# A change to a kernel

A Trainium2 kernel in Tile. Each change is traced through the code before it is run; then its result is given, and at the end why.

## The inputs

From the reference program:

~~~python
D_MODEL = 1024
BATCH = 1
SEQ = 512
DEPTH = 1
GRID_W = 64
CTX_LEN = 256
D_MIX = D_MODEL
RET_HEADS = 4
RET_WIDTH = D_MIX // 2
RET_DK = RET_WIDTH // RET_HEADS
RET_DV = RET_WIDTH // RET_HEADS
GLA_HEADS = 4
GLA_WIDTH = D_MIX - RET_WIDTH
GLA_DV = GLA_WIDTH // GLA_HEADS
GLA_DK = GLA_DV // 2
GLA_RANK = 16
GLA_GATE_NORM = 16.0
CHUNK = 64
ROPE_BASE = 10000.0
N_KEYS = 128
N_EXPERTS = N_KEYS * N_KEYS
PEER_HEADS = 8
PEER_TOPK = 16
PEER_DQ = 256
PEER_BLOCK = 128
N_MOD = 6
EPS = 1e-6
IN_SIZES = (RET_WIDTH, RET_WIDTH, RET_WIDTH, RET_WIDTH,
            GLA_HEADS * GLA_DK, GLA_HEADS * GLA_DK, GLA_WIDTH, GLA_WIDTH,
            GLA_RANK, GLA_RANK)
IN_COLS = sum(IN_SIZES)
F32 = jnp.float32
PLE_DIM = 256
D_MIX_2 = D_MODEL
CONV_WIDTH = D_MIX_2 // 2
CONV_HEADS = 8
POOL_WIDTH = D_MIX_2 - CONV_WIDTH
POOL_WINDOWS = (2, 4, 8, 16)
POOL_GROUP = POOL_WIDTH // len(POOL_WINDOWS)
IN_PROJ_WIDTH = 3 * CONV_WIDTH + POOL_WIDTH
CONV_K = 3
PEER_QDIM = 256
def setup_inputs(seed=0):
    out = dict(first_inputs(seed))
    for name, value in second_inputs(seed + 1).items():
        if name != "x":
            out[name + "_2"] = value
    return out
def setup_inputs(seed=0):
    import zlib
    import numpy as np
    out = dict(_drawn_inputs(seed))
    spreads = {}
    factors = {'norm1_w': 2.829,
     'gla_gk_bias_f': 3.721,
     'gla_gk_bias_b': 3.542,
     'g_ple_2': 7.811,
     'norm2_w': 2.708}
    for name, (base, spread) in spreads.items():
        noise = np.random.default_rng([zlib.crc32(name.encode()), seed]).standard_normal(out[name].shape)
        drawn = base * np.exp(spread * noise) if base else spread * noise
        out[name] = __import__('jax').numpy.asarray(drawn.astype(out[name].dtype))
    for name, factor in factors.items():
        out[name] = (out[name] * factor).astype(out[name].dtype)
    return out
~~~

## The kernel

This version passes the check below. Parts that the changes do not touch are left out, as marked.

~~~python
import math
from contextlib import ExitStack
import numpy as np
import concourse.bass as bass
import concourse.tile as tile
from concourse import mybir
from concourse._compat import with_exitstack
F32 = mybir.dt.float32
F32R = mybir.dt.float32r
I32 = mybir.dt.int32
U32 = mybir.dt.uint32
U8 = mybir.dt.uint8
F16 = mybir.dt.float16
BF = mybir.dt.bfloat16
AF = mybir.ActivationFunctionType
OP = mybir.AluOpType
AX = mybir.AxisListType
P = 128
T = 512
D = 1024
NT = 4
KK = 8
EPS = 1e-6
NEG = -3.0e38
COLS = {}
_o = 0
for _n, _w in (("norm1", 8), ("norm2", 8), ("bmod", 48), ("gmix", 8), ("gffn", 8), ("gple", 8),
               ("pscale", 4), ("conv", 12), ("decay", 8)):
    COLS[_n] = (_o, _o + _w)
    _o += _w
NCOLS = _o
NC54 = 54
N_KEYS = 128
ND = 384
GC = 16
NCH = ND // GC
RING = 35
RB = 6
SG = 32
JG = 8
NS0 = 2
NSP = 20
FG = 1.0
FR = 0.5
LJ = 2
EA = 6
J0 = 4
UW = 2.5
ORD = (2, 0, 1)
LH = 3
XC = (10, 11)
GS = 3
WSC = 32768.0
RECTS = ((0, 0, 1, 16), (16, 1, 1, 8), (24, 2, 2, 5), (34, 4, 4, 3), (46, 8, 8, 1))
ROW0 = [float(o + i * nb) for o, _, na, nb in RECTS for i in range(na)]
ORDER = mybir.DependencyInfo(mybir.DependencyClass.NoSync, mybir.DependencyReason.DATA)
def f32(ap):
    return ap.bitcast(F32)
@with_exitstack
def kernel_body(ctx: ExitStack, tc: tile.TileContext, A, out, dbg=None):
    nc = tc.nc
    dbg = dbg or {}
    def dump(name, ap):
        if name in dbg:
            nc.sync.dma_start(dbg[name], ap)
    def mkpool(st, name, **kw):
        return st.enter_context(tc.tile_pool(name=name, bufs=1, reuse_waits="tile", **kw))
    const = mkpool(ctx, "const")
    hpool = mkpool(ctx, "hpool")
    wraw = ctx.enter_context(tc.tile_pool(name="wraw", bufs=4))
    whl = ctx.enter_context(tc.tile_pool(name="whl", bufs=3))
    small = ctx.enter_context(tc.tile_pool(name="small", bufs=4))
    psum = ctx.enter_context(tc.tile_pool(name="psum", bufs=6, space=bass.MemoryType.PSUM))
    psumd = ctx.enter_context(tc.tile_pool(name="psumd", bufs=2, space=bass.MemoryType.PSUM))
    def bank(name="bk"):
        return psum.tile([P, 512], F32, name=name, tag="bk")
    def dbank(name="dnb"):
        return psumd.tile([P, 512], F32, name=name, tag="dnb")
    def hpair(name):
        return tuple(hpool.tile([P, KK, T], F32R, name=f"{name}{n}", tag=f"h{n}") for n in ("hi", "lo"))
    def cload(name, shape, dt=F32, src=None):
        t = const.tile(shape, dt, name=f"c_{name}", tag=f"c_{name}")
        nc.sync.dma_start(t, A[name] if src is None else src)
        return t
    def brow(name, pool, tag=None, row=0):
        t = pool.tile([P, D], F32, name=f"row_{name}_{row}", tag=tag or f"row_{name}_{row}")
        a = A[name]
        nc.sync.dma_start(t, bass.AP(tensor=a.tensor, offset=a.offset + row * D, ap=[[0, P], [1, D]]))
        return t
    ident = cload("ident", [P, P])
    cols = cload("cols", [P, NCOLS])
    iof = cload("iota128", [P, P])
    iota2 = const.tile([P, P, 2], F16, name="iota2")
    nc.vector.tensor_copy(iota2, iof.unsqueeze(2).to_broadcast([P, P, 2]))
    zero16 = const.tile([P, P], BF, name="zero16")
    nc.vector.memset(zero16, 0.0)
    def col(name, i=None):
        a, b = COLS[name]
        return cols[:, a:b] if i is None else cols[:, a + i:a + i + 1]
    mhalf = const.tile([P, 1], F32, name="mhalf")
    nc.vector.memset(mhalf, -0.5)
    const.tile([P, 8], F32, name="skew0")
    def split_to(hi, lo, src, gp=False):
        nc.scalar.copy(hi, src)
        (nc.gpsimd if gp else nc.vector).tensor_tensor(lo, src, f32(hi), OP.subtract)
    def split(raw, gp=False):
        hi = whl.tile([P, D], F32R, name="whi", tag="whi")
        lo = whl.tile([P, D], F32R, name="wlo", tag="wlo")
        split_to(hi, lo, raw, gp)
        return hi, lo
    def piece(src):
        raw = wraw.tile([P, D], F32, name="raw", tag="raw")
        nc.sync.dma_start(raw, src)
        return raw
    def stream(srcs):
        srcs = list(srcs)
        nxt = split(piece(srcs[0]))
        for i in range(len(srcs)):
            cur = nxt
            if i + 1 < len(srcs):
                nxt = split(piece(srcs[i + 1]))
            yield cur
    def mm3(o, lt, rt, start, stop):
        nc.tensor.matmul(o, lt[0], rt[0], start=start, stop=False)
        nc.tensor.matmul(o, lt[0], rt[1], start=False, stop=False)
        nc.tensor.matmul(o, lt[1], rt[0], start=False, stop=stop)
    def proj_t(o, w, ht, n0, n1):
        hi, lo = w
        for k in range(KK):
            mm3(o, (hi[:, k * P:(k + 1) * P], lo[:, k * P:(k + 1) * P]),
                (ht[0][:, k, n0:n1], ht[1][:, k, n0:n1]), k == 0, k == KK - 1)
    def hs(ht, k, t):
        return ht[0][:, k, t * P:(t + 1) * P], ht[1][:, k, t * P:(t + 1) * P]
    def proj_n(ws, outs):
        for q in range(4):
            hi, lo = next(ws)
            for o, ht, t in outs:
                for s in range(2):
                    k = 2 * q + s
                    mm3(o, hs(ht, k, t), (hi[:, s * 512:(s + 1) * 512], lo[:, s * 512:(s + 1) * 512]),
                        k == 0, k == KK - 1)
    def rstd(src, scr):
        ss = small.tile([P, 1], F32, name="ss", tag="ss")
        nc.scalar.activation(scr, src, AF.Square, accum_out=ss)
        nc.vector.tensor_scalar(ss, ss, 1.0 / D, EPS, OP.mult, OP.add)
        r = small.tile([P, 1], F32, name="rs", tag="rs")
        nc.gpsimd.tensor_tensor(r, ss, mhalf, OP.pow)
        return r
    def norm_rows(src, pool):
        xn = pool.tile([P, D], F32, name="xn", tag="xn", bufs=NT)
        r = rstd(src, xn)
        nc.vector.tensor_scalar(xn, src, r, None, OP.mult)
        return xn
    def to_t(xs, acol, bcol, ht, pool):
        n = len(xs) * P
        for k in range(KK):
            b = bank("tp")
            for i, x in enumerate(xs):
                nc.tensor.transpose(b[:, i * P:(i + 1) * P], x[:, k * P:(k + 1) * P], ident)
# ... lines 160 to 163 left out
            else:
                h = pool.tile([P, 512], F32, name="hev", tag="hev", bufs=2)
# ... lines 166 to 168 left out
    def to_tile(x, t, ht):
        ts = slice(t * P, (t + 1) * P)
        for g in range(2):
            b = dbank("tt")
            for i in range(4):
                k = 4 * g + i
                nc.tensor.transpose(b[:, i * P:(i + 1) * P], x[:, k * P:(k + 1) * P], ident)
            hi, lo = (h[:, 4 * g:4 * g + 4, ts] for h in ht)
            v = b.rearrange("p (k t) -> p k t", k=4)
            nc.scalar.copy(hi, v)
            nc.vector.tensor_tensor(lo, v, f32(hi), OP.subtract)
    res_n = [0]
    res_st = [None]
    def ctx_resid():
        res_n[0] += 1
        res_st[0] = ExitStack()
        pl = res_st[0].enter_context(tc.tile_pool(name=f"resid{res_n[0]}", bufs=1, side="right", reuse_waits="tile"))
        return pl.tile([P, NT, D], F32, name=f"xres{res_n[0]}")
    def spill(x, name):
        d = tc.dram_tile([P, NT, D], F32, name=name)
        nc.sync.dma_start(d, x)
        res_st[0].close()
        return d
    rows = []
    def rows_of(colaps, pool):
        n = len(colaps) * 8
        cs = pool.tile([P, n], F32, name="rcols")
        for i, c in enumerate(colaps):
            nc.vector.tensor_copy(cs[:, 8 * i:8 * i + 8], c)
        b = dbank("rowb")
        nc.tensor.transpose(b[0:n, 0:P], cs, ident)
        rs = pool.tile([n, P], F32, name="rrows")
        nc.scalar.copy(rs, b[0:n, 0:P])
        d = tc.dram_tile([len(colaps), D], F32, name="drows")
        nc.sync.dma_start(d.rearrange("a (k p) -> (a k) p", p=P), rs)
        rows.append(d)
    def row_of(i, pool, name):
        t = pool.tile([P, D], F32, name=name, tag=name)
        nc.sync.dma_start(t, rows[0][i:i + 1, :].to_broadcast([P, D]))
        return t
    def peer(ht, xnat, wq, keys, down, dnT, up, act_fn, xsp, gi, tag, prep):
        G = tc.dram_tile([NCH, P, N_KEYS, GC], F32, name=f"G{tag}")
        with ExitStack() as es:
            pool = lambda n, st=es: st.enter_context(tc.tile_pool(name=f"{n}{tag}", bufs=1, reuse_waits="tile"))
            keep = pool("keep")
            ids = keep.tile([P, 128], I32, name="ids")
            wts = keep.tile([P, 128], F32, name="wts")
            ast = ExitStack()
            acts = ast.enter_context(tc.tile_pool(name=f"acts{tag}", bufs=1, side="right", reuse_waits="tile"))
# ... lines 218 to 224 left out
            NA = N_KEYS - RB
            def slot(j):
                if j >= NA:
                    return actb.tile([P, ND], F32, name=f"actb{j}")
                return acts.tile([P, ND], F32, name="actv", tag="actv", bufs=RING)
            def down_j(j, gpl):
                w = split(piece(A[dnT][j]), gp=gpl)
                b = dbank()
                proj_t(b[:, :ND], w, ht, 0, ND)
                a = slot(j)
                nc.scalar.activation(a, b[:, :ND], act_fn)
                return a
            lo_on = [False]
            def early():
                for j in range(NA - NSP, NA):
                    nc.sync.dma_start(aspill[j - NA + NSP], down_j(j, lo_on[0]))
                    yield
                for j in list(range(NA, N_KEYS)) + list(range(RING)):
                    ring[j] = down_j(j, lo_on[0])
                    yield
            ev = early()
            credit = [0.0]
            def fill(n, gpl=False):
                lo_on[0] = gpl
                credit[0] += n
                while credit[0] >= 1.0:
                    credit[0] -= 1.0
                    next(ev, None)
            V = rp.tile([P, NT, 2, 8, 16], F32, name="V", tag="V")
            IX = rp.tile([P, NT, 2, 8, 16], U32, name="IX", tag="IX")
            def topk(hp, kt, qt):
                h, half = divmod(hp, 2)
                sb = bank()
                for t in range(NT):
                    nc.tensor.matmul(sb[:, t * P:(t + 1) * P], qt[:, t * P:(t + 1) * P], kt, start=True, stop=True)
                sc = r1.tile([P, T], F32, name="sc", tag="sc", bufs=2)
                nc.scalar.copy(sc, sb)
                s2 = r1.tile([P, T], F32, name="s2", tag="s2", bufs=1)
# ... lines 263 to 277 left out
            for hp in range(17):
                if hp < 16:
                    kt = r1.tile([P, P], F32, name="kt", tag="kt", bufs=3)
                    nc.sync.dma_start(kt, A[keys][hp])
                    b = bank()
                    proj_t(b, next(ws), ht, 0, T)
                    qt = r1.tile([P, T], F32, name="qt", tag="qt", bufs=2)
# ... lines 285 to 292 left out
            def tree(M, o):
                for n in (1, 2, 4):
                    nc.vector.tensor_tensor(M[:, 0:16:2 * n], M[:, 0:16:2 * n], M[:, n:16:2 * n], OP.add)
                nc.vector.tensor_tensor(o, M[:, 0], M[:, 8], OP.add)
            def route(t, box):
                IB = r2.tile([P, 2, 16, 8], BF, name="IB", tag="IB")
                DI = r2.tile([P, 2, 15, 8], BF, name="DI", tag="DI")
                nc.vector.tensor_copy(IB.rearrange("p s k h -> p s h k"), IX[:, t])
                nc.vector.tensor_tensor(DI, IB[:, :, 1:16], IB[:, :, 0:15], OP.subtract)
                C = r2.tile([P, 8, NC54], F32, name="C", tag="C")
# ... lines 303 to 308 left out
                TS = r2.tile([P, 8, 16], F32, name="TS", tag="TS")
                PX = r2.tile([P, 8, 16], U32, name="PX", tag="PX")
                C2 = r2.tile([P, 8, NC54], F32, name="C2", tag="C2")
# ... lines 312 to 325 left out
                PK = r2.tile([P, 128], BF, name="PK", tag="PK")
                nc.vector.tensor_copy(PK.rearrange("p (k h) -> p h k", h=8), PX)
                WX = r2.tile([P, 8, 16], F32, name="WX", tag="WX")
# ... lines 329 to 331 left out
                GE = r2.tile([P, 15, 128], BF, name="GE", tag="GE")
                MA = r2.tile([P, 16, 128], BF, name="MA", tag="MA")
                MB = r2.tile([P, 16, 128], BF, name="MB", tag="MB")
                i1 = r2.tile([P, 128], F32, name="i1", tag="i1")
                i2 = r2.tile([P, 128], F32, name="i2", tag="i2")
                st = r2.tile([P, 128], BF, name="st", tag="st")
# ... lines 338 to 360 left out
                sm = r2.tile([P, 8], F32, name="sm", tag="sm")
                nc.vector.tensor_reduce(sm, WX, AX.X, OP.add)
                nc.vector.reciprocal(sm, sm)
                W = wts if t == NT - 1 else r2.tile([P, 128], F32, name="W", tag="W")
# ... lines 365 to 368 left out
                if t == NT - 1:
                    t1 = r2.tile([P, 2, 128], F32, name="t1", tag="t1")
# ... lines 371 to 375 left out
                yield
                b = bank()
                for n, src in enumerate((i1, i2, W)):
                    nc.tensor.transpose(b[:, n * P:(n + 1) * P], src, ident)
                tt = r2.tile([P, 4, P], F16, name="tt", tag="tt", bufs=2)
# ... lines 381 to 384 left out
            idu = keep.tile([P, 128], I32, name="idu")
            def gen(t, tt, side):
                for c in range(P // GC):
                    stg = gp.tile([P, N_KEYS, GC], F32, name="stg", tag="stg", bufs=2)
                    for q in range(GC // 8):
# ... lines 390 to 393 left out
                        oh = [gp.tile([P, 4, P, 2], F16, name=f"oh{n}", tag=f"oh{n}", bufs=2) for n in range(4)]
# ... lines 395 to 399 left out
                        for g in range(2):
                            b = bank()
                            for i in range(4):
                                for s in range(2):
# ... lines 404 to 411 left out
            def act_j(j):
                if j < NA - NSP:
                    ring[j] = down_j(j, False)
                else:
                    a = slot(j)
                    nc.sync.dma_start(a, aspill[j - NA + NSP])
                    ring[j] = a
            boxes = [[] for _ in range(NT)]
# ... lines 420 to 431 left out
            def gather(tab, ix, s, nm):
                g = lp.tile([P, D], F32, name=nm, tag="rows", bufs=4)
                nc.gpsimd.indirect_dma_start(out=g, out_offset=None, in_=tab,
                                             in_offset=bass.IndirectOffsetOnAxis(ap=ix[:, s:s + 1], axis=0))
                return g
            lp.tile([P, 8], F32, name="skew")
            acc = [lp.tile([P, D], F32, name=f"acc{i}") for i in range(2)]
            dots = lp.tile([P, 128], F32, name="dots")
            cf = lp.tile([P, 128], F32, name="cf")
            def sparse_ops():
                for s0 in range(0, 128, SG):
                    for s in range(s0, s0 + SG):
                        g = gather(A[down], ids, s, "gd")
                        scr = lp.tile([P, D], F32, name="dscr", tag="dscr")
# ... lines 446 to 459 left out
            for _ in range(NS0):
                next(sp)
            ob = {t: [bank(f"ob{t}{f}") for f in range(2)] for t in ORD}
            def ups(t, j, wh, wl, uh, ul):
                ts = slice(t * P, (t + 1) * P)
                for lh, r in ((wh, uh), (wh, ul), (wl, uh)):
                    for f in range(2):
                        nc.tensor.matmul(ob[t][f], lh[:, ts], r[:, f * 512:(f + 1) * 512],
                                         start=j == 0 and r is uh and lh is wh,
                                         stop=j == N_KEYS - 1 and lh is wl)
            last = []
            def finish(t):
                for f in range(2):
                    cs = slice(f * 512, (f + 1) * 512)
                    o = acc[0][:, cs] if t == NT - 1 else ob[t][f]
                    if gi is not None:
                        tmp = fq.tile([P, 512], F32, name="ftmp", tag="ftmp", bufs=2)
                        nc.vector.tensor_tensor(tmp, o, grow[:, cs], OP.mult)
                        o = tmp
                    nc.vector.tensor_tensor(xo[:, t, cs], xo[:, t, cs], o, OP.add)
                fin(t)
            gt = None
            for j in range(N_KEYS):
                if j == NA:
                    for _ in sp:
                        pass
                    ast.close()
                    xo = ctx_resid()
                    for t in (NT - 1,) + ORD:
                        nc.sync.dma_start(xo[:, t, :], xsp[:, t, :])
                    fqs = ExitStack()
                    fq = fqs.enter_context(tc.tile_pool(name=f"fq{tag}", bufs=1, side="right", reuse_waits="tile"))
                    if gi is not None:
                        grow = row_of(gi, fq, "grow")
                    fin = prep(xo, fq, lp)
                    nc.vector.tensor_tensor(acc[0], acc[0], acc[1], OP.add)
                    finish(NT - 1)
                if j % JG == 0:
                    gt = lp.tile([P, NCH, JG, GC], F32, name="gt", tag="gt", bufs=2)
                    nc.sync.dma_start(gt, G[:, :, j:j + JG, :].rearrange("c i j t -> i c j t"))
                a = ring.pop(j)
                wv = lp.tile([P, NCH, GC], F32, name="wv", tag="wv", bufs=2)
                pace = nc.vector.tensor_tensor(wv, a.rearrange("p (c t) -> p c t", t=GC), gt[:, :, j % JG, :], OP.mult)
                wv = wv.rearrange("p c t -> p (c t)")
                wh = lp.tile([P, ND], F32R, name="wvh", tag="wvh", bufs=max(2, LJ))
                wl = lp.tile([P, ND], F32R, name="wvl", tag="wvl", bufs=max(2, LJ))
                nc.scalar.copy(wh, wv)
                nc.vector.tensor_tensor(wl, wv, f32(wh), OP.subtract)
                uh, ul = split(piece(A[up][j]))
                if j < N_KEYS - LJ:
                    for t in ORD:
                        ups(t, j, wh, wl, uh, ul)
                else:
                    last.append((j, wh, wl, uh, ul))
                if j + RING < NA:
                    act_j(j + RING)
                unit = lambda n: UW * n - (UW - 1) * max(0, n - (NA - RING - NSP))
                done = max(0, unit(j + 1) - unit(J0)) * (256 - NS0) / (unit(N_KEYS - EA) - unit(J0))
                while nsp[0] < min(256, NS0 + done):
                    o = next(sp, None)
                    nsp[0] += 1
                    if o is not None:
                        tc.add_manual_dep(o.ins, pace.ins.name, ORDER, reason="pace")
            for t in ORD:
                for v in last:
                    ups(t, *v)
                finish(t)
            return xo, fqs
    mc = ExitStack()
    mcp = mkpool(mc, "mc")
    MC = mcp.tile([P, 16, 2], F32, name="MC")
    MX = mcp.tile([P, 32], F32, name="MX")
    a1 = mcp.tile([P, 2, 8], F32, name="a1")
    a2col = mcp.tile([P, 8], F32, name="a2col")
    bm0 = COLS["bmod"][0]
    hx = hpair("hx")
    m1 = ExitStack()
    f1 = mkpool(m1, "f1")
    hcs = ExitStack()
    hcp = mkpool(hcs, "hcp")
    hcp.tile([P, 8], F32, name="skewc")
    hc = tuple(hcp.tile([P, KK, 256], F32R, name=f"hc{n}") for n in ("hi", "lo"))
    f1t = lambda n, w=T: f1.tile([P, w], F32, name=n)
    Rk = [f1t(f"rk{h}", 768) for h in range(4)]
    Rq = [f1t(f"rq{h}") for h in range(4)]
    f1.tile([P, 8], F32, name="skewk")
    wgk = f1.tile([P, 3, D], F32R, name="wgk", tag="RV")
    Y = [None] * 4 + [f1t(f"y{h}") for h in range(4, 8)]
    ones = f1t("ones", P)
    epsc = f1t("epsc", 1)
    lg = f1t("lg", 16)
    cos, sin = f1t("cos"), f1t("sin")
    with ExitStack() as es:
        fs = mkpool(es, "fs")
        fs.tile([P, 16], F32, name="skews")
        cT = fs.tile([P, 8, 2], F32, name="cT")
        nc.sync.dma_start(cT, A["cT"])
        nc.scalar.activation(cT, cT, AF.Silu)
        c4 = fs.tile([P, 8, 4], F32R, name="c4")
        split_to(c4[:, :, 0:2], c4[:, :, 2:4], cT)
        xsrc = [A["x"][i * P:(i + 1) * P, :] for i in range(NT)] + [A["ctx"][i * P:(i + 1) * P, :] for i in range(2)]
        xin = [fs.tile([P, D], F32, name=f"xin{i}") for i in range(6)]
        xT = fs.tile([P, KK, 768], F32, name="xT")
        def norm_in(i):
            scr = fs.tile([P, D], BF, name="sqs", tag="sqs", bufs=1)
            r = rstd(xin[i], scr)
            nc.vector.tensor_scalar(xin[i], xin[i], r, None, OP.mult)
        def tr_in(k, i0, i1, b, cp):
            for i in range(i0, i1):
                nc.tensor.transpose(b[:, (i - i0) * P:(i - i0 + 1) * P], xin[i][:, k * P:(k + 1) * P], ident)
            cp(xT[:, k, i0 * P:i1 * P], b[:, :(i1 - i0) * P])
        for i in range(NT):
            nc.sync.dma_start(xin[i], xsrc[i])
        early = [tuple(fs.tile([P, D], F32R, name=f"wlr{n}") for n in "hl"),
                 tuple(wgk[:, n, :] for n in range(2))]
        eb = [dbank("elr"), dbank("egk")]
        for n in range(16):
            g, r = divmod(n, 4)
            hf, kk = divmod(r, 2)
            if r == 0:
                mbk = bank("mbk")
            w = split(piece(A["w_modN"][n]))
            for k4 in range(4):
                for i in range(2):
                    nc.tensor.matmul(mbk[0:4, hf * 256:(hf + 1) * 256], c4[:, 4 * kk + k4, :],
                                     w[i][:, k4 * 256:(k4 + 1) * 256],
                                     start=r == 0 and k4 == 0 and i == 0, stop=r == 3 and k4 == 3 and i == 1)
            if n < NT:
                norm_in(n)
            if n in XC:
                i = NT + XC.index(n)
                nc.sync.dma_start(xin[i], xsrc[i])
            if n in (2, 3):
                i = n - 2
                split_to(early[i][0], early[i][1], piece(A["w_inT"][i]))
            if r < 3:
                continue
            for k in (2 * g, 2 * g + 1):
                tr_in(k, 0, NT, bank("tp"), nc.scalar.copy)
            mrow = fs.tile([4, 512], F32, name="mrow", tag="mrow", bufs=2)
            nc.scalar.copy(mrow, mbk[0:4, :])
            mb = bank("mcb")
            for i in range(4):
                nc.tensor.transpose(mb[:, 4 * i:4 * i + 4], mrow[:, i * P:(i + 1) * P], ident[0:4, 0:4])
            mcl = fs.tile([P, 4, 2], F32, name="mcl", tag="mcl", bufs=2)
            mv = mb[:, 0:16].rearrange("p (n c) -> p n c", c=4)
            gk = slice(2 * g, 2 * g + 2)
            nc.scalar.copy(mcl, mv[:, :, 2:4])
            nc.vector.tensor_tensor(mcl, mv[:, :, 0:2], mcl, OP.add)
            nc.vector.tensor_tensor(MC.rearrange("p (h n) c -> p h n c", h=2)[:, :, gk, :],
                                    mcl.rearrange("p (h n) c -> p h n c", h=2),
                                    cols[:, bm0:bm0 + 16].rearrange("p (h n) -> p h n", h=2)[:, :, gk].unsqueeze(3)
                                    .to_broadcast([P, 2, 2, 2]), OP.add)
            nc.vector.scalar_tensor_tensor(a1[:, :, gk], MC[:, 8 + 2 * g:10 + 2 * g, :].rearrange("p n c -> p c n"), 1.0,
                                           col("norm1")[:, gk].unsqueeze(1).to_broadcast([P, 2, 2]), OP.add, OP.mult)
            for k in (2 * g, 2 * g + 1):
                h = xT[:, k, 0:T]
                nc.vector.tensor_scalar(h, h, a1[:, 0, k:k + 1], MC[:, k, 0:1], OP.mult, OP.add)
                split_to(hx[0][:, k, :], hx[1][:, k, :], h)
            for b, w in zip(eb, early):
                for k in (2 * g, 2 * g + 1):
                    mm3(b, (w[0][:, k * P:(k + 1) * P], w[1][:, k * P:(k + 1) * P]),
                        (hx[0][:, k, :], hx[1][:, k, :]), k == 0, k == KK - 1)
        for i in range(2):
            norm_in(NT + i)
        for k in range(KK):
            tr_in(k, NT, 6, bank("tp"), nc.scalar.copy)
            h = xT[:, k, T:768]
            nc.vector.tensor_scalar(h, h, a1[:, 1, k:k + 1], MC[:, k, 1:2], OP.mult, OP.add)
            split_to(hc[0][:, k, :], hc[1][:, k, :], h)
        ebc = [bank(f"ebc{i}") for i in range(2)]
        for b, w in zip(ebc, early):
            proj_t(b[:, :256], w, hc, 0, 256)
    RV = f1.tile([P, 6, 512], F32, name="RV", tag="RV")
    nc.vector.memset(ones, 1.0 / P)
    nc.vector.memset(epsc, EPS)
    gls = ExitStack()
    gl = mkpool(gls, "gl", side="right")
    Gq = [gl.tile([P, T], F32, name=f"gq{h}") for h in range(2)]
    Gk = [gl.tile([P, 768], F32, name=f"gk{h}") for h in range(2)]
    GV = gl.tile([P, 6, 512], F32, name="GV")
    LA = gl.tile([P, 6, 512], F32, name="LA")
    lrs = ExitStack()
    lr = mkpool(lrs, "lr")
    LR = lr.tile([33, 768], F32, name="LR")
    gup = lr.tile([33, 512], F32, name="gup")
    lmin = lr.tile([P, 6, 512], F32, name="lmin")
    names = ["lr", "gk0", "gk1", "gq0", "gq1", "rk0", "rk1", "rk2", "rk3", "rq0", "rq1", "rq2", "rq3"]
    tsrc = {n: A["w_inT"][i] for i, n in enumerate(
        ["lr", "gk0", "gk1", "rk0", "rk1", "rk2", "rk3", "gq0", "gq1", "rq0", "rq1", "rq2", "rq3"])}
    seq = ([tsrc["gk1"]] + [A["w_inN"][4 + q] for q in range(4)]
           + [A["w_inN"][q] for q in range(4)] + [tsrc[n] for n in names[3:]]
           + [A["w_inT"][13 + i] for i in range(8)])
    ws = stream(seq)
    def rope(dst, b, scale):
        rot = f1.tile([P, T], F32, name="rot", tag="rot")
        nc.scalar.activation(rot[0:64], b[64:128], AF.Copy, scale=scale)
        nc.scalar.activation(rot[64:128], b[0:64], AF.Copy, scale=scale)
        nc.vector.scalar_tensor_tensor(dst, b, scale, cos, OP.mult, OP.mult)
        nc.gpsimd.tensor_tensor(rot, rot, sin, OP.mult)
        nc.vector.tensor_tensor(dst, dst, rot, OP.add)
    def tproj(kind):
        bc = None
        if kind in ("lr", "gk0"):
            b, bc = eb.pop(0), ebc.pop(0)
        else:
            w = next(ws)
            b = dbank()
            proj_t(b, w, hx, 0, T)
            if kind[:2] in ("gk", "rk"):
                bc = dbank()
                proj_t(bc[:, :256], w, hc, 0, 256)
        if kind == "lr":
            nc.scalar.copy(LR[0:32, 256:768], b[0:32])
            nc.scalar.copy(LR[0:32, 0:256], bc[0:32, :256])
            return
        i = int(kind[2])
        if kind[:2] == "gk":
            nc.scalar.copy(Gk[i][:, 256:768], b)
            nc.scalar.copy(Gk[i][:, 0:256], bc[:, :256])
        elif kind[:2] == "rk":
            nc.scalar.activation(Rk[i][:, 0:256], bc[:, :256], AF.Copy, scale=P ** -0.5)
            rope(Rk[i][:, 256:768], b, P ** -0.5)
        elif kind[:2] == "gq":
            nc.scalar.activation(Gq[i], b, AF.Copy, scale=0.125)
        else:
            rope(Rq[i], b, 1.0)
    nc.sync.dma_start(gup, A["gup"])
    nc.vector.memset(LR[32:33, :], 1.0)
    nc.sync.dma_start(cos, A["cos"])
    nc.sync.dma_start(sin, A["sin"])
    tproj("lr")
    tproj("gk0")
    nc.scalar.activation(lg[:, 8:16], col("decay"), AF.Abs)
    nc.scalar.activation(lg[:, 8:16], lg[:, 8:16], AF.Exp, scale=-1.0)
    nc.scalar.activation(lg[:, 8:16], lg[:, 8:16], AF.Ln, bias=1.0)
    nc.vector.scalar_tensor_tensor(lg[:, 0:8], col("decay"), 0.0, lg[:, 8:16], OP.min, OP.subtract)
    nc.vector.tensor_scalar(lg[:, 8:16], lg[:, 0:8], -1.0, None, OP.mult)
    for c in range(6):
        b = bank()
        nc.tensor.matmul(b, LR[:, c * P:(c + 1) * P], gup, start=True, stop=True)
        nc.scalar.activation(LA[:, c, :], b, AF.Abs)
        nc.vector.tensor_scalar(lmin[:, c, :], b, 0.0, None, OP.min)
    nc.scalar.activation(LA, LA, AF.Exp, scale=-1.0)
    nc.scalar.activation(LA, LA, AF.Ln, bias=1.0)
    nc.vector.tensor_tensor(LA, lmin, LA, OP.subtract)
    nc.vector.tensor_scalar(LA, LA, 1.0 / 16.0, None, OP.mult)
    tproj("gk1")
    for dst in (GV, RV):
        bs = [(bank(), hc, 0), (bank(), hc, 1)] + [(bank(), hx, t) for t in range(NT)]
        proj_n(ws, bs)
        for c, (b, _, _) in enumerate(bs):
            nc.scalar.copy(dst[:, c, :], b)
    lrs.close()
    gws = ExitStack()
    gw = mkpool(gws, "gw", side="right")
    trif = gw.tile([P, 2, P], F32, name="trif")
    nc.sync.dma_start(trif, A["tri"])
    midc = gw.tile([P, 4], F32, name="midc")
    nc.sync.dma_start(midc, A["midc"])
    cmask = gw.tile([P, 2, P], U8, name="cmask")
    cmf = gw.tile([P, 2, P], F32, name="cmf", tag="kn")
    nc.sync.dma_start(cmf, A["cmask"])
    nc.vector.tensor_copy(cmask, cmf)
    pmt = [gw.tile([P, 2, 2, P], F32, name=f"pm{i}") for i in range(4)]
    for i in range(4):
        nc.gpsimd.memset(pmt[i], 0.0)
    order = ((0, 1, 2, 3, 4, 5), (1, 0, 5, 4, 3, 2))
    def head_ms(o, sq):
        nc.scalar.activation(sq, o, AF.Square)
        ms = bank()
        nc.tensor.matmul(ms, ones, sq, start=True, stop=True)
        return ms
    def rsqrt_into(dst, srcs):
        for d, m in zip(dst, srcs):
            nc.scalar.activation(d, m, AF.Ln, bias=epsc)
        for d in dst:
            nc.scalar.activation(d, d, AF.Exp, scale=-0.5)
    def gla():
        for pr in range(2):
            EP, EN, FA, KN, SP = [], [], [], [], []
            for d in range(2):
                c0 = d * 256 + pr * P
                dx, dc = bank(), bank()
                for c in range(6):
                    o = dc[:, c * P:(c + 1) * P] if c < 2 else dx[:, (c - 2) * P:(c - 1) * P]
                    nc.tensor.matmul(o, LA[:, c, c0:c0 + P], trif[:, d, :], start=True, stop=True)
                for c in range(6):
                    nc.tensor.matmul(dc[:, 256 + 2 * c:258 + 2 * c], LA[:, c, c0:c0 + P], midc[:, 2 * d:2 * d + 2],
                                     start=True, stop=True)
                ep = gw.tile([P, 768], F32, name=f"ep{d}", tag=f"ep{d}")
                en = gw.tile([P, 768], F32, name=f"en{d}", tag=f"en{d}")
                em = gw.tile([P, 12], F32, name=f"em{d}", tag=f"em{d}")
                fac = gw.tile([P, 6], F32, name=f"fac{d}", tag=f"fac{d}")
                nc.scalar.activation(en[:, :256], dc[:, :256], AF.Exp, scale=-1.0)
                nc.scalar.activation(en[:, 256:], dx, AF.Exp, scale=-1.0)
                nc.scalar.activation(ep[:, :256], dc[:, :256], AF.Exp)
                nc.scalar.activation(em, dc[:, 256:268], AF.Exp)
                nc.scalar.activation(ep[:, 256:], dx, AF.Exp)
                nc.vector.tensor_tensor(en, Gk[pr], en, OP.mult)
                last = P - 1 if d == 0 else 0
                for i in range(1, 6):
                    c, pc = order[d][i], order[d][i - 1]
                    nc.vector.tensor_tensor(fac[:, i:i + 1], ep[:, pc * P + last:pc * P + last + 1],
                                            em[:, 2 * c:2 * c + 1], OP.mult)
                nc.vector.tensor_tensor(ep[:, 256:], Gq[pr], ep[:, 256:], OP.mult)
                EP.append(ep)
                EN.append(en)
                FA.append(fac)
                yield
            for d in range(2):
                kb, kb2 = bank(), bank()
                for i in range(5):
                    pc = order[d][i]
                    nc.tensor.transpose(kb[:, i * P:(i + 1) * P] if i < 4 else kb2[:, :P],
                                        EN[d][:, pc * P:(pc + 1) * P], ident)
                kn = gw.tile([P, 5, P], F32, name="kn", tag="kn")
# ... lines 777 to 781 left out
                S = {}
                for i in range(5):
                    if i % 2 == 0:
                        ub = bank()
                    u = ub[:, (i % 2) * 256:(i % 2) * 256 + 256]
                    pc, c = order[d][i], order[d][i + 1]
                    nc.tensor.matmul(u, kn[:, i, :], GV[:, pc, pr * 256:(pr + 1) * 256], start=True, stop=True)
                    st = gw.tile([P, P], F32, name=f"S{d}_{i}", tag=f"S{d}_{i}")
# ... lines 790 to 801 left out
                yield
            obs = [bank("gob") for _ in range(2)]
            def scores(c2):
                pms = []
                for s in range(2):
                    rr = slice(64 * s, 64 * s + 64)
                    sb = bank()
                    for i in range(4):
                        c, d = c2 + i // 2, i % 2
# ... lines 811 to 833 left out
            sq = [f1.tile([P, T], F32, name="hsq", tag="hsq"),
                  gw.tile([P, 5, P], F32, name="kn", tag="kn").rearrange("p a b -> p (a b)")[:, 0:T]]
# ... lines 836 to 839 left out
    def masks(h, pl):
        tm = pl.tile([P, 896], F32, name="tm", tag="tm", bufs=1 if pl is fr0 else 2)
        nc.vector.tensor_scalar(tm, rt, lg[:, h:h + 1], None, OP.mult)
        nc.vector.scalar_tensor_tensor(tm, rt, lg[:, 12 + h:13 + h], tm, OP.mult, OP.min)
        nc.scalar.activation(tm, tm, AF.Exp)
        nc.vector.tensor_tensor(tm[:, 384:512], tm[:, 384:512], ident, OP.add)
        cm = pl.tile([P, 2, 640], F32, name="cm", tag="cm", bufs=1 if pl is fr0 else 2)
        nc.scalar.activation(cm[:, 0], rt[:, 256:896], AF.Exp, scale=lg[:, h:h + 1], bias=bf[:, h:h + 1])
        nc.scalar.activation(cm[:, 1], rt[:, 256:896], AF.Exp, scale=lg[:, 12 + h:13 + h], bias=bf[:, 4 + h:5 + h])
        nc.vector.tensor_tensor(cm[:, 0], cm[:, 0], cm[:, 1], OP.add)
        return tm, cm
    def ret():
        mk = mk0
        for h in range(4):
            tm, cm = mk
            ob = bank("rob")
            def score(j):
                sb = bank()
                nc.tensor.matmul(sb, Rk[h][:, j * P:(j + 1) * P], Rq[h], start=True, stop=True)
                ps = fr0.tile([P, T], F32, name="ps", tag="ps", bufs=2)
                if j < 2:
                    m = cm[:, 0, 128 - 128 * j:640 - 128 * j]
                else:
                    m = tm[:, 384 - 128 * (j - 2):896 - 128 * (j - 2)]
                nc.vector.tensor_tensor(ps, sb, m, OP.mult)
                return ps
# ... lines 866 to 877 left out
    def steps(it, n):
        for _ in range(n):
            next(it, None)
    g = gla()
    for n in names[3:5]:
        tproj(n)
    for n in names[5:9]:
        tproj(n)
        steps(g, GS)
    hcs.close()
    fr0s = ExitStack()
    fr0 = mkpool(fr0s, "fr0")
    rt = fr0.tile([P, 896], F32, name="rt")
    nc.sync.dma_start(rt, A["rtab"])
    bf = fr0.tile([P, 8], F32, name="bf")
    nc.vector.tensor_scalar(bf[:, 0:4], lg[:, 0:4], 256.0, None, OP.mult)
    nc.vector.tensor_scalar(bf[:, 4:8], lg[:, 4:8], 512.0, None, OP.mult)
    for n in names[9:]:
        tproj(n)
        steps(g, GS)
    mk0 = masks(0, fr0)
# ... lines 899 to 905 left out
    for h in range(4):
        Y[h] = fr.tile([P, T], F32, name=f"y{h}")
    MS = [fr.tile([P, T], F32, name=f"ms{h}") for h in range(4)]
    GT = [fr.tile([P, T], F32, name=f"gt{h}") for h in range(8)]
    sx = brow("cc", fr, row=0)
    nc.scalar.activation(sx, sx, AF.Silu)
    def modcol(n):
        w = piece(A["w_modT"][n])
        scr = fr.tile([P, D], BF, name="mscr", tag="mscr")
        nc.vector.scalar_tensor_tensor(scr, w, 1.0, sx, OP.mult, OP.mult, accum_out=MX[:, n:n + 1])
    r = ret()
    next(r)
    for n in range(8):
        for i in range(4):
            modcol(4 * n + i)
        b = dbank()
        proj_t(b, next(ws), hx, 0, T)
        nc.scalar.copy(GT[n], b)
# ... lines 924 to 943 left out
    for i in range(NT):
        nc.sync.dma_start(xres[:, i, :], A["x"][i * P:(i + 1) * P, :])
    ples = tc.dram_tile([P, NT, D], F32, name="ples")
    with ExitStack() as es:
# ... lines 948 to 950 left out
        pt = fo.tile([P, 2, T], F32, name="pt")
        nc.sync.dma_start(pt, A["pT"])
        fo.tile([P, 8], F32, name="skewp")
        pth = fo.tile([P, 2, T], F32R, name="pth")
        ptl = fo.tile([P, 2, T], F32R, name="ptl")
# ... lines 956 to 959 left out
        for f in range(2):
            cs = slice(f * 512, (f + 1) * 512)
            bs = [(bank(), y, t) for t in range(NT)]
            proj_n(ws, bs)
            for b, _, t in bs:
                tmp = fo.tile([P, 512], F32, name="otmp", tag="otmp", bufs=2)
# ... lines 966 to 969 left out
        for f in range(2):
            hi, lo = next(ws)
            for t in range(NT):
                b = dbank()
                for k in range(2):
                    mm3(b, (pth[:, k, t * P:(t + 1) * P], ptl[:, k, t * P:(t + 1) * P]),
                        (hi[:, k * 512:(k + 1) * 512], lo[:, k * 512:(k + 1) * 512]), k == 0, k == 1)
                pv = fo.tile([P, 512], F32, name="pv", tag="pv", bufs=2)
                nc.scalar.copy(pv, b)
                nc.sync.dma_start(ples[:, t, f * 512:(f + 1) * 512], pv)
        dump("x1", xres)
        xsp = spill(xres, "xsp1")
# ... lines 982 to 985 left out
        xl = hpool.tile([P, D], F32, name="xl", tag="xl")
# ... lines 987 to 993 left out
    def prep2(xo, fq, lp):
# ... lines 995 to 998 left out
        def half(b, w, n0, n1):
            proj_t(b[:, n0:n1], w, ht, n0, n1)
        def fin(t):
            x = xo[:, t, :]
            xw = fq.tile([P, D], F32, name="xw", tag="xw", bufs=2)
            nc.vector.tensor_tensor(xw, x, nf, OP.mult)
            h = fq.tile([P, D], F32, name="xh", tag="xh", bufs=2)
            m1, m2, v1, v2 = (small.tile([P, 1], F32, name=n, tag=n) for n in ("ss", "ss2", "sq1", "sq2"))
            r1, r2 = (small.tile([P, 1], F32, name=n, tag=n) for n in ("rs", "rs2"))
# ... lines 1008 to 1017 left out
            if t == ORD[0]:
                for i in range(LH):
                    if i < 2:
                        w = tuple(lp.tile([P, D], F32, name="wx", tag="rows", bufs=4).bitcast(F32R) for _ in range(2))
                        split_to(w[0], w[1], piece(A["w_in2T"][seq2[i]]))
                    else:
                        w = split(piece(A["w_in2T"][seq2[i]]))
                    b = bank()
                    ws.append(w)
                    blks.append(b)
# ... lines 1028 to 1035 left out
    with ExitStack() as es:
        f3 = mkpool(es, "g3")
        hx = hm[0]
        icnt = f3.tile([P, 4, T], F32, name="icnt")
        nc.sync.dma_start(icnt, A["icnt"])
        pw = f3.tile([P, 4, P], F32, name="pw")
        nc.sync.dma_start(pw, A["pool_w"])
        Y = [f3.tile([P, T], F32, name=f"y2{k}") for k in range(8)]
        ws = stream([A["w_in2T"][n] for n in seq2[LH:]] + [A["w_o2"][i] for i in range(8)])
        def blk():
            if blks:
                return blks.pop(0)
            b = bank()
            proj_t(b, next(ws), hx, 0, T)
            return b
        def pooled(g, po):
            pb = dbank()
            nc.tensor.matmul(pb, pw[:, g, :], po, start=True, stop=True)
            nc.scalar.activation(Y[4 + g], pb, AF.Copy, scale=col("pscale", g))
        pend = None
        for i in range(4):
            bu = blk()
            w = 2 << i
            u = f3.tile([P, T + 16], F32, name="pu", tag="pu", bufs=2)
# ... lines 1060 to 1062 left out
            while k < w:
                nx = f3.tile([P, T + 16], F32, name="pa", tag="pa", bufs=3)
# ... lines 1065 to 1067 left out
            po = f3.tile([P, T], F32, name="po", tag="po", bufs=2)
# ... lines 1069 to 1071 left out
            v = f3.tile([P, T], F32, name="cv", tag="cv", bufs=2)
# ... lines 1073 to 1075 left out
            z = f3.tile([P, T + 2], F32, name="cz", tag="cz", bufs=2)
            nc.gpsimd.memset(z, 0.0)
            nc.vector.tensor_tensor(z[:, 1:T + 1], bc, v, OP.mult)
            yv = f3.tile([P, T], F32, name="cy", tag="cy", bufs=2)
# ... lines 1080 to 1088 left out
        for f in range(2):
            cs = slice(f * 512, (f + 1) * 512)
            bs = [(bank(), y, t) for t in range(NT)]
            proj_n(ws, bs)
            for b, _, t in bs:
# ... lines 1094 to 1101 left out
        xl = hpool.tile([P, D], F32, name="xl2", tag="xl")
        nc.vector.tensor_tensor(xl, xs[NT - 1], grow, OP.mult)
    hp = []
    def prep3(xo, fq, lp):
        gp = brow("rows", fq, row=3)
        hp.append(hpair("hp"))
        def fin(t):
            x = xo[:, t, :]
            h = fq.tile([P, D], F32, name="xh", tag="xh", bufs=2)
            r = rstd(x, h)
            nc.vector.scalar_tensor_tensor(h, x, r, gp, OP.mult, OP.mult)
            to_tile(h, t, hp[0])
        return fin
    xres, fqs = peer(hx2, xl, "w_q2T", "keys2T", "eu", "euT", "ev", AF.Gelu_apprx_tanh, xsp, None, "2", prep3)
    dump("x4", xres)
    with ExitStack() as es:
        f0 = mkpool(es, "t0")
        wp = []
        f0.tile([P, 8], F32, name="skewg")
        for i in range(8):
            w = tuple(f0.tile([P, D], F32R, name=f"wp{i}{n}") for n in ("h", "l"))
            split_to(w[0], w[1], piece(A["w_pg"][i]))
            wp.append(w)
        pp = f0.tile([P, NT, D], F32, name="pp")
        nc.sync.dma_start(pp, ples)
        gf = brow("rows", f0, row=4)
        for t in (NT - 1,) + ORD:
            sq = small.tile([P, 2], F32, name="sq", tag="sq")
            for f in range(2):
                cs = slice(f * 512, (f + 1) * 512)
                b = bank()
                proj_n(iter(wp[4 * f:4 * f + 4]), [(b, hp[0], t)])
                x = xres[:, t, cs]
                g = f0.tile([P, 512], F32, name="gate", tag="gate", bufs=2)
# ... lines 1136 to 1139 left out
            ss, r = (small.tile([P, 1], F32, name=n, tag=n) for n in ("ss", "rs"))
# ... lines 1141 to 1143 left out
            for f in range(2):
                x = xres[:, t, f * 512:(f + 1) * 512]
                nc.vector.scalar_tensor_tensor(x, x, r, gf[:, f * 512:(f + 1) * 512], OP.mult, OP.mult)
                nc.sync.dma_start(out[t * P:(t + 1) * P, f * 512:(f + 1) * 512], x)
    fqs.close()
    res_st[0].close()
    mc.close()
def _tblk(w):
    n = w.shape[1] // P
    return w.reshape(KK, P, n, P).transpose(2, 1, 0, 3).reshape(n, P, D)
def _nblk(w):
    k, n = w.shape[0] // 256, w.shape[1] // 512
    return w.reshape(k, 2, P, n, 512).transpose(3, 0, 2, 1, 4).reshape(n * k, P, D)
def _vcol(v):
    return v.reshape(-1, P).T
def _experts(A, dn, up, d, u):
    A[dn] = d
    A[dn + "T"] = d.reshape(N_KEYS, N_KEYS, KK, P).transpose(1, 3, 2, 0).reshape(N_KEYS, P, D)
    A[up] = u.reshape(N_KEYS, N_KEYS, D).transpose(1, 0, 2)
def _prep(i):
    f = np.float32
    g = {k: np.asarray(v) for k, v in i.items()}
    A = {}
# ... lines 1167 to 1180 left out
    sp = np.split(w, np.cumsum([512, 512, 512, 512, 256, 256, 512, 512]), axis=1)
    rq, rk, rv, rg, gq, gk, gv, gg, lr = sp
    lr = np.concatenate([lr, np.zeros((D, P - 32), f)], axis=1)
    A["w_inT"] = _tblk(np.concatenate([lr, gk, rk, gq, rq, rg, gg], axis=1))
    A["w_inN"] = _nblk(np.concatenate([rv, gv], axis=1))
    gup = np.zeros((33, 512), f)
    gup[0:16, 0:256] = g["gla_gk_up_f"][0]
# ... lines 1188 to 1223 left out
def kernel(**inputs):
# ... lines 1225 to 1228 left out
    for name, a in _prep(inputs).items():
        arrays[f"in_{name}"] = a
        aps[name] = nc.dram_tensor(f"in_{name}", a.shape, mybir.dt.from_np(a.dtype), kind="ExternalInput").ap()
    o = nc.dram_tensor("out_0_dram", (T, D), F32, kind="ExternalOutput").ap()
# ... lines 1233 to 1237 left out
~~~

## The check

Each version is built for the chip and then run in the instruction-level simulator with its race detector on. The run must end, and the outputs must be finite and agree with the reference within bounds. A version can fail by a data race, a semaphore race, a deadlock, NaN or inf, wrong values, a read of memory that it has not written, or a refusal by the build. The simulator fills memory that was never written with NaN and refuses most reads of bytes that still belong to an earlier tile. Tile gives a tile its slot at its first write; tiles of one tag take their slots in the order in which the code first writes them, while other ready work may be reordered; a deadlock over slots is found when the kernel is built.

## Change 1, to the kernel above

~~~diff
--- before.py
+++ after.py
@@ -48,7 +48,6 @@
 UW = 2.5
 ORD = (2, 0, 1)
 LH = 3
-XC = (10, 11)
 GS = 3
 WSC = 32768.0
 RECTS = ((0, 0, 1, 16), (16, 1, 1, 8), (24, 2, 2, 5), (34, 4, 4, 3), (46, 8, 8, 1))
@@ -541,9 +540,9 @@
     hc = tuple(hcp.tile([P, KK, 256], F32R, name=f"hc{n}") for n in ("hi", "lo"))
     f1t = lambda n, w=T: f1.tile([P, w], F32, name=n)
     Rk = [f1t(f"rk{h}", 768) for h in range(4)]
-    Rq = [f1t(f"rq{h}") for h in range(4)]
     f1.tile([P, 8], F32, name="skewk")
     wgk = f1.tile([P, 3, D], F32R, name="wgk", tag="RV")
+    wgl = f1.tile([P, 2, D], F32R, name="wgl", tag="RQ")
     Y = [None] * 4 + [f1t(f"y{h}") for h in range(4, 8)]
     ones = f1t("ones", P)
     epsc = f1t("epsc", 1)
@@ -571,8 +570,8 @@
         for i in range(NT):
             nc.sync.dma_start(xin[i], xsrc[i])
         early = [tuple(fs.tile([P, D], F32R, name=f"wlr{n}") for n in "hl"),
-                 tuple(wgk[:, n, :] for n in range(2))]
-        eb = [dbank("elr"), dbank("egk")]
+                 tuple(wgk[:, n, :] for n in range(2)), tuple(wgl[:, n, :] for n in range(2))]
+        eb = [dbank("elr"), dbank("egk"), bank("egl")]
         for n in range(16):
             g, r = divmod(n, 4)
             hf, kk = divmod(r, 2)
@@ -586,11 +585,11 @@
                                      start=r == 0 and k4 == 0 and i == 0, stop=r == 3 and k4 == 3 and i == 1)
             if n < NT:
                 norm_in(n)
-            if n in XC:
-                i = NT + XC.index(n)
-                nc.sync.dma_start(xin[i], xsrc[i])
-            if n in (2, 3):
-                i = n - 2
+            if n == 15:
+                for i in (NT, NT + 1):
+                    nc.sync.dma_start(xin[i], xsrc[i])
+            if n in (1, 2, 3):
+                i = n - 1
                 split_to(early[i][0], early[i][1], piece(A["w_inT"][i]))
             if r < 3:
                 continue
@@ -627,10 +626,12 @@
             h = xT[:, k, T:768]
             nc.vector.tensor_scalar(h, h, a1[:, 1, k:k + 1], MC[:, k, 1:2], OP.mult, OP.add)
             split_to(hc[0][:, k, :], hc[1][:, k, :], h)
-        ebc = [bank(f"ebc{i}") for i in range(2)]
+        ebc = [bank(f"ebc{i}") for i in range(3)]
         for b, w in zip(ebc, early):
             proj_t(b[:, :256], w, hc, 0, 256)
     RV = f1.tile([P, 6, 512], F32, name="RV", tag="RV")
+    RQ = f1.tile([P, 4, T], F32, name="RQ", tag="RQ")
+    Rq = [RQ[:, h, :] for h in range(4)]
     nc.vector.memset(ones, 1.0 / P)
     nc.vector.memset(epsc, EPS)
     gls = ExitStack()
@@ -647,7 +648,7 @@
     names = ["lr", "gk0", "gk1", "gq0", "gq1", "rk0", "rk1", "rk2", "rk3", "rq0", "rq1", "rq2", "rq3"]
     tsrc = {n: A["w_inT"][i] for i, n in enumerate(
         ["lr", "gk0", "gk1", "rk0", "rk1", "rk2", "rk3", "gq0", "gq1", "rq0", "rq1", "rq2", "rq3"])}
-    seq = ([tsrc["gk1"]] + [A["w_inN"][4 + q] for q in range(4)]
+    seq = ([A["w_inN"][4 + q] for q in range(4)]
            + [A["w_inN"][q] for q in range(4)] + [tsrc[n] for n in names[3:]]
            + [A["w_inT"][13 + i] for i in range(8)])
     ws = stream(seq)
@@ -660,7 +661,7 @@
         nc.vector.tensor_tensor(dst, dst, rot, OP.add)
     def tproj(kind):
         bc = None
-        if kind in ("lr", "gk0"):
+        if eb:
             b, bc = eb.pop(0), ebc.pop(0)
         else:
             w = next(ws)
@@ -690,6 +691,7 @@
     nc.sync.dma_start(sin, A["sin"])
     tproj("lr")
     tproj("gk0")
+    tproj("gk1")
     nc.scalar.activation(lg[:, 8:16], col("decay"), AF.Abs)
     nc.scalar.activation(lg[:, 8:16], lg[:, 8:16], AF.Exp, scale=-1.0)
     nc.scalar.activation(lg[:, 8:16], lg[:, 8:16], AF.Ln, bias=1.0)
@@ -704,7 +706,6 @@
     nc.scalar.activation(LA, LA, AF.Ln, bias=1.0)
     nc.vector.tensor_tensor(LA, lmin, LA, OP.subtract)
     nc.vector.tensor_scalar(LA, LA, 1.0 / 16.0, None, OP.mult)
-    tproj("gk1")
     for dst in (GV, RV):
         bs = [(bank(), hc, 0), (bank(), hc, 1)] + [(bank(), hx, t) for t in range(NT)]
         proj_n(ws, bs)
~~~

### Trace

1. The diff, hunk by hunk.
 - `XC` is removed.
 - In pool `f1`, four `rq{h}` tiles leave. `wgl` `[P, 2, D]` F32R arrives under tag `RQ`.
 - `early` gains a third pair, the slices of `wgl`. `eb` gains `bank("egl")`, tag `bk`.
 - The loads of `xin[4]` and `xin[5]` move from n = 10, 11 to n = 15. The early weight splits move from n in (2, 3) to n in (1, 2, 3), with `i = n - 1`.
 - `ebc` grows from two banks to three.
 - `RQ` `[P, 4, T]` F32 takes tag `RQ`, and `Rq` becomes its four slices.
 - `seq` loses its first entry, `tsrc["gk1"]`.
 - `tproj` tests `if eb:` instead of the kind.
 - `tproj("gk1")` moves up behind `tproj("gk0")`.

2. Names. The only printed uses of `XC` were `if n in XC` and `XC.index(n)`, and both are gone. `Rq` is now bound after the `with` block of `fs`. Its printed readers are `tproj` (`rope(Rq[i], b, 1.0)`) and `ret` (`score`), both run later, and nothing inside the block names it. Binding is in order.

3. Space and shape of tag `RQ`. `wgl` is 2·1024·4 = 8192 bytes per partition and `RQ` is 4·512·4 = 8192. The four removed tiles were 4·2048 = 8192. Pool `f1` keeps its total; only the position of the 32-byte `skewk` among its tiles moves. Alignment stays at 32 bytes, a multiple of the 4-byte element that the Trainium skill on SBUF asks of an operand start.

4. Which weights does each early pair hold? For n = 1, i = 0 loads `w_inT[0]`, n = 2 loads `[1]`, n = 3 loads `[2]`. The matrix is `concatenate([lr, gk, rk, gq, rq, rg, gg])`, with `lr` padded to 128 columns and `gk` 256 wide, so the blocks are lr, gk0, gk1. Block 2 is gk1, which also agrees with the `tsrc` list.

5. Are the splits traced before the first reader? The first reader of `early` is at n = 3, behind `if r < 3: continue`. The split at n = 3 stands above that line, so `wgl[:, 0]` and `wgl[:, 1]` are fully written first. `split_to` uses a ScalarE copy from F32 to F32R and a VectorE subtract, all in SBUF with 128 partitions and 1024 elements. The loop `for b, w in zip(eb, early)` now pairs three with three.

6. Accumulation into `egl`. At g = 0, k = 0 and 1: the first `mm3` has start true, only for k = 0. At g = 1, k = 2 and 3 accumulate. At g = 3, k = 6 and 7, with stop at k = 7. Could another group clear its bits? A start clears the bits of its own 2 KiB bank only, by the Trainium skill on PSUM. `egl` is a whole-bank tile `[P, 512]` F32, and two live tiles do not share a bank. The partial sum survives the transposes and the `mbk` groups that go to other banks.

7. Does holding `egl` starve tag `bk`, which has 6 slots? At g = 0 the first writes come in the order `mbk`, `tp`, `tp`, `mcb`, then `egl`. The first four are released by the copies into `mrow` and `xT` and by the reads of `mv`. In g = 1..3, one slot is held and five serve `mbk`, two `tp` and `mcb`, four in all. None of their releases waits for a read of `egl`. Would the fifth and later tiles be forced onto the slot of `egl`? Slots come from the free ones at first write, so a long-lived bank is passed over. No cycle follows here.

8. After the loop: eight `tp` banks rotate through five slots, each released by its copy into `xT`. Then `ebc0..2` are written: 1 + 3 = 4 held, 2 free. `tproj` then reads `elr` with `ebc0`, `egk` with `ebc1`, `egl` with `ebc2`. These copies target `LR` and `Gk`, which are already declared in open pools and need no PSUM slot. All four `bk` slots become free without help from later work.

9. The six banks of the `LA` loop need `LR`, written by `tproj("lr")` (rows 0 to 31) and the memset of row 32. The two free slots suffice to start, and the rest follow. `proj_n` for `GV` then needs six banks live at once. With `egl` and `ebc2` emptied before it in code order, by `tproj("gk1")`, all six can be free. Left at its old place that call would also have been before `GV`; the move is harmless. The two `dnb` slots are emptied by lr and gk0.

10. The `eb`/`ebc` pops. Calls are lr, gk0, gk1, popping index 0 each time: (elr, ebc0), (egk, ebc1), (egl, ebc2). For gk1, `i = int("gk1"[2])` = 1, so `Gk[1][:, 256:768]` takes `b` and `[:, 0:256]` takes `bc[:, :256]`. Then `eb` is empty, and the fourth call, gq0, takes the `else` branch. `ebc2` was filled by `proj_t(b[:, :256], w, hc, 0, 256)` over k = 0..7, with start and stop in place.

11. The weight stream. `stream` is a generator, so nothing was drawn before. The first draw is now in `proj_n` for `GV`: `w_inN[4..7]`, the gv half of `concatenate([rv, gv])`. `RV` takes `w_inN[0..3]`. Then `names[3:]` gives gq0, gq1, rk0..3, rq0..3, the order in which `names[3:5]`, `names[5:9]` and `names[9:]` are called. The eight `w_inT[13+i]` go to the `GT` loop. Dropping one entry matches exactly the one dropped draw.

12. Reuse of tag `RQ`, one slot. The last readers of `wgl` are the matmuls into `ebc2`. The first write of `RQ` is the `scalar_tensor_tensor` in `rope` for rq0, far behind. All readers of `wgl` are traced before `RQ` is written, so the tile release orders the write after them. Does anything read `RQ` unwritten? `rope` writes all 512 columns of slice h for rq0..rq3, and `ret` starts after `names[9:]`. The slices are dim 0 partitions with a unit-step run of 512, legal as a moving F32 operand. Part of `ret` is left out, but the slice has the same `[P, T]` shape as the old tile.

13. The late loads. At n = 15, `xin[4]` and `xin[5]` are loaded from `xsrc[4]` and `[5]`, the ctx rows. `norm_in(NT + i)` follows after the loop and reads them through the same tiles, so the DMA completion is waited for. The `tr_in(k, 0, NT, ...)` calls in the loop read only 0..3. Only time can be lost.

14. Staging pools. The third `piece` at n = 1 takes one `raw` slot of 4 and is released by the two readers in `split_to`, neither of which waits on a later piece.

15. Weighing. No fault was found. The riskiest new access is the long-held `egl` bank inside the six-slot rotation; five slots cover four transient banks, and `tproj("gk1")` frees it before the six-bank `GV` group. The next is the reuse of `wgl` by `RQ`, closed by the tile release after the `ebc2` matmuls. The forecast is a pass.

Verdict before the run: it passes the check (chance of passing: 86 in 100).

### Result

The version passed the check. It also gave the right result on a Trainium2 chip.

## Why change 1 passed

A near version read memory that it had not written, or went out of bounds:

~~~text
RuntimeError: Attempt to read data for sbuf tensor wgl_113 (id: 25) accessed memory that's uninitialized
~~~

From that version to this one:

~~~diff
--- before.py
+++ after.py
@@ -589,6 +589,6 @@
                 for i in (NT, NT + 1):
                     nc.sync.dma_start(xin[i], xsrc[i])
-            if n in (2, 3, 4):
-                i = n - 2
+            if n in (1, 2, 3):
+                i = n - 1
                 split_to(early[i][0], early[i][1], piece(A["w_inT"][i]))
             if r < 3:
~~~

The easiest place to break was the first read of `wgl`. The pair loop `for b, w in zip(eb, early)` sits below `if r < 3: continue`, so it first runs at n = 3, with g = 0 and r = 3. It now pairs three banks with three weight pairs, so `wgl` must be split by then. The line `if n in (1, 2, 3):` with `i = n - 1` does this: i = 0, 1, 2 at n = 1, 2, 3, and the last split is traced just above the `continue` test of the same trip.

The near version had `if n in (2, 3, 4):` with `i = n - 2`. There n = 3 writes only `early[1]`, and `early[2]` is written at n = 4. The matmuls of n = 3 therefore read `wgl` before any write, which matches the message naming `wgl_113` as uninitialized. The rule comes from the code's trace order and from the message: Tile orders a read after writes already traced, not after a write that comes later in the code.

The remaining risks close too. `gk1` uses block 2, `seq` drops one entry for one dropped draw, and `RQ` takes over 8192 bytes from `wgl` after the matmuls into `ebc2`.

The trace in hindsight. The forecast was right. Step 5 decided it: it put the first read at n = 3 behind `if r < 3: continue` and the `wgl` split above it in the same trip. No step that the verdict rests on is false. Step 3 is inexact where it says that only `skewk` moves: the line of `wgk` (tag `RV`) also stands ahead of the tag `RQ` tile now, whereas it stood behind the four `rq{h}` tiles before. The recounts hold: 8192 bytes on both sides of tag `RQ`, four `bk` slots held after `ebc2`, and block 2 as gk1. The pass settles the slot doubts of steps 7 to 9 for the build, and the chip's right result supports the values. Step 12 touched left-out lines of `ret` and relied on the unchanged `[P, T]` slice shape. Step 15 ranked the held `egl` bank first, whereas the near version's fault lay at the place step 5 examined.

To carry over. When a prefetched weight pair is added to a loop that also consumes all pairs, compute the iteration of the first consumption and check that the new pair's write is traced before it, in that trip or an earlier one.
